# A change to a kernel

A Trainium2 kernel in raw Bass. Each change is traced through the code before it is run; then its result is given, and at the end why.

## The inputs

From the reference program:

~~~python
D_MODEL = 1024
BATCH = 1
SEQ = 512
DEPTH = 1
DEC_BATCH = 8
DEC_SEQ = 1
PAST_LEN = 4096
PAGE_SIZE = 128
D_A = D_MODEL
D_B = D_MODEL
N_MEM = 256
N_XHEADS = 4
D_XHEAD = D_MODEL // N_XHEADS
D_X = N_XHEADS * D_XHEAD
N_BRANCH = 3
K_A = 3
K_B = 31
D_FF = -(-8 * D_MODEL // (3 * 256)) * 256
SPLIT_SIZES = (D_A, D_A, D_A, D_B, D_B, D_X, N_BRANCH * D_MODEL)
D_IN = sum(SPLIT_SIZES)
EPS = 1e-6
kernel_name = "gated_branch_conv_xattn_decoder_step"
_drawn_inputs = setup_inputs
def setup_inputs(seed: int = 0) -> dict:
    key = jax.random.key(seed)
    ks = jax.random.split(key, 32)
    f32 = jnp.float32
    def nrm(k, shape, scale):
        return jax.random.normal(k, shape, f32) * scale
    def gain(k, shape):
        return 1.0 + 0.05 * jax.random.normal(k, shape, f32)
    L = DEPTH
    return {
        "x_prompt": nrm(ks[0], (BATCH, SEQ, D_MODEL), 1.0),
        "x_sample": nrm(ks[1], (DEC_BATCH, DEC_SEQ, D_MODEL), 1.0),
        "mem_prompt": nrm(ks[2], (BATCH, N_MEM, D_MODEL), 1.0),
        "cache_mem_k": nrm(ks[3], (L, DEC_BATCH, N_MEM, N_XHEADS, D_XHEAD), 1.0),
        "cache_mem_v": nrm(ks[4], (L, DEC_BATCH, N_MEM, N_XHEADS, D_XHEAD), 1.0),
        "state_conv_a": nrm(ks[5], (L, DEC_BATCH, K_A - 1, D_A), 1.0),
        "state_conv_b": nrm(ks[6], (L, DEC_BATCH, K_B - 1, D_B), 1.0),
        "norm_mix": gain(ks[7], (L, D_MODEL)),
        "w_in": nrm(ks[8], (L, D_MODEL, D_IN), D_MODEL ** -0.5),
        "b_gate": nrm(ks[9], (L, N_BRANCH * D_MODEL), 0.1),
        "conv_a_w": nrm(ks[10], (L, K_A, D_A), K_A ** -0.5),
        "w_out_a": nrm(ks[11], (L, D_A, D_MODEL), D_A ** -0.5),
        "conv_b_w": nrm(ks[12], (L, K_B, D_B), K_B ** -0.5),
        "conv_b_bias": nrm(ks[13], (L, D_B), 0.1),
        "ln_b_g": gain(ks[14], (L, D_B)),
        "ln_b_b": nrm(ks[15], (L, D_B), 0.1),
        "w_out_b": nrm(ks[16], (L, D_B, D_MODEL), D_B ** -0.5),
        "norm_mem": gain(ks[17], (L, D_MODEL)),
        "w_k": nrm(ks[18], (L, D_MODEL, N_XHEADS, D_XHEAD), D_MODEL ** -0.5),
        "w_v": nrm(ks[19], (L, D_MODEL, N_XHEADS, D_XHEAD), D_MODEL ** -0.5),
        "w_out_x": nrm(ks[20], (L, D_X, D_MODEL), D_X ** -0.5),
        "w_o": nrm(ks[21], (L, D_MODEL, D_MODEL), D_MODEL ** -0.5),
        "norm_ffn": gain(ks[22], (L, D_MODEL)),
        "w_ff_gate": nrm(ks[23], (L, D_MODEL, D_FF), D_MODEL ** -0.5),
        "w_ff_up": nrm(ks[24], (L, D_MODEL, D_FF), D_MODEL ** -0.5),
        "w_ff_down": nrm(ks[25], (L, D_FF, D_MODEL), D_FF ** -0.5),
        "norm_final": gain(ks[26], (D_MODEL,)),
    }
def setup_inputs(seed=0):
    import zlib
    import numpy as np
    out = dict(_drawn_inputs(seed))
    spreads = {}
    factors = {'ln_b_g': 3.178}
    for name, (base, spread) in spreads.items():
        noise = np.random.default_rng([zlib.crc32(name.encode()), seed]).standard_normal(out[name].shape)
        drawn = base * np.exp(spread * noise) if base else spread * noise
        out[name] = __import__('jax').numpy.asarray(drawn.astype(out[name].dtype))
    for name, factor in factors.items():
        out[name] = (out[name] * factor).astype(out[name].dtype)
    return out
~~~

## The kernel

This version passes the check below. Parts that the changes do not touch are left out, as marked.

~~~python
import itertools
from contextlib import ExitStack
import numpy as np
import concourse.bass as bass
from concourse import mybir
P = 128
D = 1024
KT = D // P
TP, TS = 512, 8
TOK = TP + TS
HALF = TOK // 2
N_MEM, NH, DH = 256, 4, 256
# ... lines 13 to 15 left out
CW = 256
HK = KT // 2
EPS = 1e-6
BATCHES = ((0, 2), (2, 4), (4, 7))
PAD = K_B - 1
SLOT = PAD + TOK
# ... lines 22 to 26 left out
(R_CB, R_MIX, R_BG, R_CA, R_CBIAS, R_LNG, R_LNB, R_FFN, R_MEM, R_ALL) = (
    0, 31, 32, 35, 38, 39, 40, 41, 42, 43)
PAR = R_MEM * KT
C_KV, C_B, C_Q, C_CX, C_X, C_BA, C_A, C_GB, C_OB, C_WO, C_F, C_D, C_END = (
    0, 8, 16, 20, 28, 36, 40, 48, 52, 56, 60, 82, 94)
SUB = (*range(C_B + 2), C_CX + 2, C_CX + 4)
def number_uses():
    T, n = {}, 0
    def use(name, count=1):
        nonlocal n
        T[name] = n
        n += count
    use("gm")
    use("mem", 2)
    for c in range(8):
        use(f"kv{c}")
        if 1 <= c <= NH:
            use(f"kt{c - 1}")
# ... lines 45 to 50 stand in the diff
    for h in range(NH):
        use(f"q{h}0")
# ... lines 53 to 74 left out
    use("ctail")
    use("a", 16)
# ... lines 77 to 88 stand in the diff
    use("f", 2 * FT - 4)
    for name in ("d0", "d1", "y0", "d2", "y1", "y2", "d3", "y3", "ms"):
        use(name, 1 if name == "ms" else 2)
    return T
def decoder_step(nc, x_prompt, x_sample, mem_prompt, cache_mem_k, cache_mem_v, state_conv_a,
# ... lines 94 to 99 left out
    T = number_uses()
# ... lines 101 to 105 left out
    woa, wob, wox, wo = (chunks(w[0]) for w in (w_out_a, w_out_b, w_out_x, w_o))
# ... lines 107 to 110 left out
                  for o in (mem_k_out, mem_v_out))
    xs_dram = x_sample.rearrange("s t d -> (s t) d")
# ... lines 113 to 118 stand in the diff
        return -(-off // 32) * 32
    def at(name, shape, dt, off):
        size = 4 * int(np.prod(shape[1:]))
        used[name] = off + size
        return nc.alloc_sbuf_tensor_at(name, shape, dt, offset=base + off)
    CH_B = KT * CW * 4
    o_raw, o_wh, o_wl = 0, 2 * CH_B, 4 * CH_B
    o_bh = 6 * CH_B
    ACTV = KT * TOK
    BIG = 3 * ACTV
    o_bl = o_bh + 4 * BIG
    o_ub = o_bl + 4 * BIG
    o_mg = align(o_ub + 4 * (KT + 1) * SLOT)
# ... lines 132 to 138 left out
    def part(big, n, words=ACTV, inner=TOK, skip=0):
        return big[:, n * ACTV + skip:n * ACTV + skip + words].rearrange("p (k t) -> p k t", t=inner)
    xn = [part(b, 0) for b in (big_h, big_l)]
    br = [part(b, 1) for b in (big_h, big_l)]
    zb = [part(b, 2) for b in (big_h, big_l)]
    mn = [part(b, 1, KT * N_MEM, N_MEM) for b in (big_h, big_l)]
    kT = [part(b, 2, KT * N_MEM, N_MEM) for b in (big_h, big_l)]
    vM = [part(b, 2, 2 * D, D, KT * N_MEM) for b in (big_h, big_l)]
    mid = [b[:, 0:FT * TOK].rearrange("p (k t) -> p k t", t=TOK) for b in (big_h, big_l)]
# ... lines 148 to 157 stand in the diff
    sgf = at("sgf", [P, 2, TOK], f32, o_bl + tail)
    ubyb = at("ubyb", [P, KT + 1, SLOT], f32, o_ub)
    merged = at("merged", [P, KT, TOK], f32, o_mg)
    yA = at("yA", [P, KT, TOK], f32, o_h)
    sgB = at("sgB", [P, KT, TOK], f32, o_h)
# ... lines 163 to 168 stand in the diff
    q_hl = [at(f"q_{n}", [P, 2, TOK], f32r, o_h + 8 * TOK * i) for i, n in enumerate("hl")]
    pt_hl = [at(f"pt_{n}", [P, 2, TP], f32r, o_h + 16 * TOK + 8 * TP * i) for i, n in enumerate("hl")]
    k_st = at("k_st", [P, MA, DH], f32, o_mg)
    v_st = [at("v_st0", [P, MA, DH], f32, o_p2h), at("v_st1", [P, MA, DH], f32, o_mg)]
    o_acc = at("o_acc", [P, 2, 2, DH], f32, o_p2l)
    ln_sum = at("ln_sum", [P, TOK], f32, o_p2l)
    uao = at("uao", [TS + 2, D], f32, o_p2h)
# ... lines 176 to 183 left out
    nrm_t = at("nrm_t", [P, KT, P], f32, o)
# ... lines 185 to 212 left out
    ss, rs_, mx, nb, rsum, rrec = (st[:, a:b] for a, b in ((0, 8), (8, 16), (16, 20), (20, 24), (24, 28), (28, 32)))
# ... lines 214 to 220 left out
    def param(tile, row):
        if isinstance(tile, int):
            return prm[:, row, tile:tile + 1]
        return prm_f[:, bass.ds(tile + row * KT, 1)]
    ctx = ExitStack()
    with ctx:
        acc = [ctx.enter_context(nc.psum_tensor(f"acc{n}", [P, 2, 512], f32)) for n in range(4)]
        def sem(name):
            return ctx.enter_context(nc.semaphore(name))
        acc_done = sem("acc_done")
        acc_read = sem("acc_read")
# ... lines 232 to 238 left out
        row_in = [sem(f"row_in{n}") for n in range(10)]
# ... lines 240 to 244 left out
        table_loaded = sem("table_loaded")
        refined = sem("refined")
# ... lines 247 to 253 stand in the diff
        mv_hi = sem("mv_hi")
        kv_lo = sem("kv_lo")
# ... lines 256 to 297 left out
        z_lo = sem("z_lo")
        m_sum = sem("m_sum")
        m_hi = sem("m_hi")
        m_lo = sem("m_lo")
        x_again = [sem("x_again0"), sem("x_again1")]
# ... lines 303 to 328 left out
            return i * (per_pass // 2) + turn(offset)
        def subtracted(c):
# ... lines 331 to 339 stand in the diff
            return ap.bitcast(f32)
        @block.sync
        def _(sp):
            def load(c, slot, src, col, k0=0, kn=KT):
                if not isinstance(c, int):
                    sp.wait_ge(w_rest[slot], turn(c) * 16 - 16)
                elif c - 2 in SUB:
                    sp.wait_ge(w_sub, subtracted(c - 2))
                elif c >= 2:
                    sp.wait_ge(w_rest[slot], turn(c - 2) * 16)
                sp.dma_start(w_raw[:, slot, 0:kn, :], src[:, k0:k0 + kn, bass.ds(col, CW)]) \
                    .then_inc(w_loaded[slot], 16)
            def rows(n, src):
                count = src.shape[0]
                sp.dma_start(stage[n][0:count, :], src).then_inc(row_in[n], 16)
# ... lines 355 to 357 left out
            sp.dma_start(w_raw[:, 0, 0:HK, :], wk[:, 0:HK, 0:CW]).then_inc(w_first, 16)
            rows(1, mem_prompt[0, P:2 * P, :])
            sp.dma_start(w_raw[:, 0, HK:KT, :], wk[:, HK:KT, 0:CW]).then_inc(w_loaded[0], 16)
            sp.wait_ge(row_in[1], 16)
            load(1, 1, wk, CW)
            sp.wait_ge(w_loaded[0], 16)
# ... lines 364 to 385 left out
            for j in range(8):
                load(C_A + j, j % 2, *((woa, j // 2 * CW) if j % 2 else (win, COL_GATE + BR_A * D + j // 2 * CW)))
            for j in range(4):
                load(C_GB + j, j % 2, win, COL_GATE + BR_B * D + j * CW)
            for j in range(4):
                load(C_OB + j, j % 2, wob, j * CW)
# ... lines 392 to 405 stand in the diff
            sp.dma_start(conv_a_sample[0, :, 0:1, :], state_conv_a[0, :, 1:2, :]).then_inc(stored, 16)
            with sp.Fori(0, FT // 2) as i:
# ... lines 408 to 412 left out
            sp.wait_ge(stored, 16 * 2)
            for s in range(2):
                sp.wait_ge(kv_stored[s], 16 * 4)
            sp.wait_ge(ubo_stored, 32)
            sp.wait_ge(uao_stored, 32)
            for t, scaled, count in ((0, y_dve, 1), (3, y_act, 1), (1, y_dve, 2), (4, y_act, 2), (2, y_dve, 3)):
                sp.wait_ge(scaled, count)
                if t < 4:
                    sp.dma_start(y_prompt[0, t * P:(t + 1) * P, :], y_st[:, t, :]).then_inc(y_out, 16)
                else:
                    sp.dma_start(y_sample.rearrange("s t d -> (s t) d"), ys_st[:, :]).then_inc(y_out, 16)
            sp.wait_ge(y_out, 16 * 5)
        @block.gpsimd
        def _(pool):
            nc.gpsimd.memset(ident[:, :], 0.0).then_inc(ident_made, 1)
            nc.gpsimd.memset(ones[:, 0:4], 1.0 / D).then_inc(const_made, 1)
# ... lines 429 to 440 left out
            for c in range(C_END):
                if c in SUB:
                    if 2 <= c < C_B + 2:
                        pool.wait_ge(acc_done, T[f"kv{c - 2}"] + 1)
                    elif c >= C_B + 2:
                        pool.wait_ge(acc_done, T["c1" if c == C_CX + 2 else f"cx{c - C_CX - 2}"] + (1 if c == C_CX + 2 else 2))
                    for s in range(2):
                        ks = slice(s * HK, (s + 1) * HK)
# ... lines 449 to 457 left out
        def _(act):
            def done(use):
                act.wait_ge(acc_done, use + 1)
            def hi_part(slot):
                for s in range(2):
                    ks = slice(s * HK, (s + 1) * HK)
                    nc.scalar.activation(w_h[:, slot, ks, :], w_raw[:, slot, ks, :], ACT.Copy).then_inc(w_hi, 1)
            def negative(slot):
                nc.scalar.activation(w_l[:, slot, :, :], w_raw[:, slot, :, :], ACT.Copy, scale=-1.0).then_inc(w_neg, 1)
            def split(c, slot, last_use=None):
                act.wait_ge(w_loaded[slot], (c // 2 + 1) * 16)
                if c >= 2:
                    act.wait_ge(hi_used, c - 1)
                hi_part(slot)
                if c not in SUB:
                    done(last_use)
                    negative(slot)
# ... lines 475 to 483 left out
            def parameters(w, row, count, first=0):
                src = w.rearrange("r (t p) -> (r t) p", p=P)
                a = row * KT + first
                act.dma_start(par[a % P:a % P + count, a // P, :], src[first:first + count, :]).then_inc(prow_in, 16)
# ... lines 488 to 493 left out
            def squares(n, rows):
                act.wait_ge(row_in[n], 16)
                act.wait_ge(sumsq, n)
                nc.scalar.activation(junk_norm[0:rows, :], stage[n][0:rows, :], ACT.Square,
                                     accum_out=ss[0:rows, n:n + 1]).then_inc(sumsq, 1)
            def norm_tile(use, dst, cols, rows, src=nrm_t):
                act.wait_ge(acc_read, use + 1)
                nc.scalar.activation(dst[:, :, cols], src[:, :, 0:rows], ACT.Copy).then_inc(nrm_hi, 1)
            squares(0, P)
            act.wait_ge(w_first, 16)
            nc.scalar.activation(w_h[:, 0, 0:HK, :], w_raw[:, 0, 0:HK, :], ACT.Copy).then_inc(w_hi, 1)
            squares(1, P)
            norm_tile(T["mem"], mn[0], slice(0, P), P)
            act.wait_ge(w_loaded[0], 16)
            nc.scalar.activation(w_h[:, 0, HK:KT, :], w_raw[:, 0, HK:KT, :], ACT.Copy).then_inc(w_hi, 1)
            norm_tile(T["mem"] + 1, mn[0], slice(P, 2 * P), P, nrm_2)
            def root(batch):
# ... lines 511 to 520 stand in the diff
                squares(n, P)
            root(1)
            for c in range(8):
# ... lines 524 to 545 stand in the diff
                                         ACT.Copy).then_inc(mv_hi, 1)
                dst = kout if c < 4 else vout
                act.dma_start(dst[:, :, (c % 4) * CW:(c % 4 + 1) * CW], kv_f[:, c % 2, :, :]) \
                    .then_inc(kv_stored[c % 2], 16)
                if 1 <= c <= NH:
                    use = T[f"kt{c - 1}"]
# ... lines 552 to 557 stand in the diff
            act.wait_ge(state_sum, 3)
            for p in range(4):
                u0 = T["b"] + 4 * p
                split(C_B + 2 * p + 1, 1, u0 - 1)
                for j in range(2):
                    done(u0 + j)
                    act.wait_ge(acc_read, u0)
                    nc.scalar.activation(two(sg[:, j, 2:SG]), halves(u0 + j), ACT.Sigmoid).then_inc(b_sig, 1)
                split(C_B + 2 * p + 2, 0, u0 + 1)
                if p >= 2:
                    load_k(0, p - 2)
            def probs_t(h):
                use = T[f"pt{h}"]
                done(use)
                nc.scalar.activation(pt_hl[0][:, :, :], acc[use % 4][:, :, :], ACT.Copy).then_inc(at_hi, 1)
# ... lines 573 to 581 left out
            def q_part(h, j):
# ... lines 583 to 586 left out
                nc.scalar.activation(two(q_hl[0][:, j, :]), halves(use), ACT.Copy).then_inc(q_hi, 1)
# ... lines 588 to 616 left out
            def c_copy(n, use):
                done(use)
                nc.scalar.activation(two(sg[:, n, 2:SG]), halves(use), ACT.Copy).then_inc(c_copied, 1)
# ... lines 620 to 667 left out
            for n in range(KT):
# ... lines 669 to 671 left out
                nc.scalar.activation(br[0][:, n, :], yA[:, n, :], ACT.Copy).then_inc(ba_hi, 1)
# ... lines 673 to 676 left out
            def gate_b(n, use):
# ... lines 678 to 682 left out
                nc.scalar.activation(two(sgB[:, n, :]), halves(use), ACT.Sigmoid,
                                     bias=param(n, R_BG + BR_B)).then_inc(gb_sig, 1)
# ... lines 685 to 695 left out
            def z_hi_part(k):
# ... lines 697 to 699 left out
                nc.scalar.activation(zb[0][:, k, :], ubyb[:, k, 0:TOK], ACT.Copy).then_inc(z_hi, 1)
# ... lines 701 to 714 left out
            for k in range(1, KT):
# ... lines 716 to 719 left out
                if k == 4:
                    split(C_OB, 0, gb + 7)
            z_hi_part(KT - 1)
            gate_b(7, gb + 9)
            for n in range(KT):
                if n % 2 == 0:
                    split(C_OB + n // 2 + 1, (n // 2 + 1) % 2, ob(n) - 3 if n else T["gb"] + 9)
                act.wait_ge(m_sum, n + 1)
# ... lines 728 to 735 stand in the diff
                                     scale=param(n, R_FFN)).then_inc(h_hi, 1)
                if n >= 2:
                    act.wait_ge(h_sum, n - 1)
                nc.scalar.activation(sg[:, n % 2, 0:TOK], h_sb[:, n, :], ACT.Square).then_inc(h_sq, 1)
            def middle(i, u_gate, u_up, root=False):
# ... lines 741 to 746 left out
                for j in range(2):
                    act.wait_ge(acc_read, scaled if root else scaled + j)
                    nc.scalar.activation(sgf[:, j, :], sg[:, j, 0:TOK], ACT.Sigmoid).then_inc(f_sig, 1)
                split_next(i, 2, u_gate + 1)
                for j in range(2):
                    act.wait_ge(acc_read, u_up + (1 + j))
                    nc.scalar.activation(mid_f[0][:, bass.ds(i * (2 * TOK) + j * TOK, TOK)], sg[:, j, 0:TOK],
                                         ACT.Copy).then_inc(f_hi, 1)
# ... lines 755 to 788 left out
            act.wait_ge(refined, 20)
            for y, r in ((y_st[:, 3, :], rfin[:, 3:4]), (ys_st[:, :], rfin[0:TS, 4:5])):
                nc.scalar.activation(y, y, ACT.Copy, scale=r).then_inc(y_act, 1)
        @block.vector
        def _(dve):
            V = nc.vector
            def done(use):
                dve.wait_ge(acc_done, use + 1)
# ... lines 797 to 799 left out
            def step(ins):
                nonlocal steps
                ins.then_inc(refined, 1)
                steps += 1
                dve.wait_ge(refined, steps)
# ... lines 805 to 810 left out
            def mean_rows(batch):
                a, b = BATCHES[batch]
                dve.wait_ge(sumsq, b)
                V.scalar_tensor_tensor(ss[:, a:b], ss[:, a:b], 1.0 / D, ones[:, 4:4 + b - a], ALU.mult, ALU.add) \
                    .then_inc(meansq, 1)
            def refine_rows(batch):
                a, b = BATCHES[batch]
                v, r, t = ss[:, a:b], rs_[:, a:b], t_[:, a:b]
                dve.wait_ge(meansq, batch + 1)
                dve.wait_ge(rootsq, batch + 1)
                step(V.reciprocal(r, r))
                step(V.tensor_tensor(t, r, r, ALU.mult))
                step(V.tensor_tensor(t, t, v, ALU.mult))
                step(V.scalar_tensor_tensor(t, t, -0.5, ssy[:, 0:b - a], ALU.mult, ALU.add))
                step(V.scalar_tensor_tensor(r, t, 0.5, r, ALU.add, ALU.mult))
            def blocks(use, rows):
                return acc[use % 4][:, :, :].rearrange("p b (k r) -> p (b k) r", r=P)[:, :, 0:rows]
# ... lines 828 to 831 left out
            def norm_gain(use, gain_row, rows, buf):
                done(use)
                V.tensor_tensor(buf[:, :, 0:rows], blocks(use, rows),
                                prm[:, gain_row, :].rearrange("p (k r) -> p k r", r=1)
                                .broadcast_to([P, KT, rows]),
                                ALU.mult).then_inc(acc_read, 1)
# ... lines 838 to 843 left out
            bufs = (nrm_t, nrm_2)
            for n in range(2):
                norm_gain(T["mem"] + n, R_MEM, P, bufs[n])
            mean_rows(0)
            for n in range(2):
# ... lines 849 to 863 stand in the diff
                taps, row, samples = (PAD, R_CB, TS // 2) if c < 7 else (K_A - 1, R_CA, TS)
                prod = nrm_t[:, :, 0:samples * taps].rearrange("p k (s j) -> p k s j", j=taps)
                w = prm[:, row:row + taps, :].rearrange("p (s j) k -> p k s j", s=1) \
                    .broadcast_to([P, KT, samples, taps])
                if c > 5:
                    dve.wait_ge(state_sum, c - 5)
                else:
                    dve.wait_ge(nrm_lo, lo_count)
                V.tensor_tensor(prod, blocks(use, samples * taps).rearrange("p k (s j) -> p k s j", j=taps), w,
                                ALU.mult).then_inc(acc_read, 1)
                dve.wait_ge(acc_read, use + 1)
                dst = ysb[:, :, (c - 5) * samples:(c - 4) * samples] if c < 7 else ysa[:, :, :]
                V.tensor_reduce(dst, prod, AX.X, ALU.add).then_inc(state_sum, 1)
            for c in range(8):
# ... lines 878 to 880 left out
                    dve.wait_ge(kv_stored[c % 2], 16 * (c // 2))
                for m in range(2):
# ... lines 883 to 888 stand in the diff
                    dve.wait_ge(kv_hi, c)
                    V.tensor_tensor(kT[1][:, 2 * c - 2:2 * c, :], acc[use % 4][:, :, 0:N_MEM],
                                    f(kT[0][:, 2 * c - 2:2 * c, :]), ALU.subtract).then_inc(acc_read, 1)
                if c == 0:
                    done(T["param"])
# ... lines 894 to 902 stand in the diff
                    dve.wait_ge(mv_hi, c - 3)
                    cols = slice((c - 4) * CW, (c - 3) * CW)
                    V.tensor_tensor(vM[1][:, :, cols], kv_f[:, c % 2, :, :], f(vM[0][:, :, cols]),
                                    ALU.subtract).then_inc(kv_lo, 1)
            prep(7)
# ... lines 908 to 913 stand in the diff
                for k in steps:
                    if not isinstance(tile, int) or tile or k:
                        dve.wait_ge(cv_step, tile * K_B + min(k, K_B))
                    if k == K_B:
                        V.scalar_tensor_tensor(
                            ubyb_f[:, bass.ds(tile * SLOT + TP, TS)], ubyb_f[:, bass.ds(tile * SLOT + (SLOT + PAD + TP), TS)],
# ... lines 920 to 924 left out
                    if k == 0:
                        ins = V.tensor_scalar(y, u, w, param(tile, R_CBIAS), ALU.mult, ALU.add)
                    else:
                        ins = V.scalar_tensor_tensor(y, u, w, y, ALU.mult, ALU.add)
                    ins.then_inc(cv_step, 1)
# ... lines 930 to 953 left out
            def lo_part(use, dst, src, release=1):
# ... lines 955 to 958 left out
                ins = V.tensor_tensor(dst[1], src, f(dst[0]), ALU.subtract)
                if release:
                    ins.then_inc(acc_read, release)
            def q_lo(h, j):
# ... lines 963 to 967 left out
                V.tensor_copy(qrep[:, h % 2, j * P:(j + 1) * P].rearrange("p (s a) -> p s a", a=MA),
                              acc[use % 4][:, 1, HALF - TS:HALF].rearrange("p (s a) -> p s a", a=1)
                              .broadcast_to([P, TS, MA])).then_inc(q_rep, 1)
# ... lines 971 to 982 left out
            def sample_scores(h, u):
                dve.wait_ge(k_loaded[u], 16 * (h + 1))
                dve.wait_ge(acc_read, T[f"qr{h}"] + 1)
                for a in range(u * TS, (u + 1) * TS):
                    ins = V.scalar_tensor_tensor(k_st[:, a, :], k_st[:, a, :], 1.0, qrep[:, h % 2, :],
# ... lines 988 to 1052 left out
            def sample_sum(h):
# ... lines 1054 to 1056 left out
                for a in range(MA):
# ... lines 1058 to 1061 left out
                    if a < 2:
                        ins = V.tensor_scalar(o_, v, p, None, ALU.mult)
                    else:
                        dve.wait_ge(v_step, MA * h + a - 1)
                        ins = V.scalar_tensor_tensor(o_, v, p, o_, ALU.mult, ALU.add)
# ... lines 1067 to 1078 left out
            def sample_lo(h):
                dve.wait_ge(v_hi, h + 1)
                cols = slice(TP, TOK)
# ... lines 1082 to 1180 left out
            for k in range(KT):
                ins = V.tensor_tensor(two(ubyb[:, k, 0:TOK]), two(ubyb[:, k, 0:TOK]), halves(gb), ALU.subtract)
                ins.then_inc(ln_sub, 1)
# ... lines 1184 to 1199 left out
            def z_lo_part(k):
                dve.wait_ge(z_hi, k + 1)
                V.tensor_tensor(zb[1][:, k, :], ubyb[:, k, 0:TOK], f(zb[0][:, k, :]), ALU.subtract) \
                    .then_inc(z_lo, 1)
# ... lines 1204 to 1214 left out
                    gates_read(4)
            z_lo_part(KT - 1)
# ... lines 1217 to 1227 stand in the diff
                V.tensor_tensor(two(sgB[:, n, :]), halves(ob(n)), two(sgB[:, n, :]), ALU.mult) \
                    .then_inc(acc_read, 1 if n else 3)
                dve.wait_ge(acc_read, ob(n) + 1)
# ... lines 1231 to 1239 stand in the diff
                V.scalar_tensor_tensor(hg[1][:, n, :], h_sb[:, n, :], param(n, R_FFN), f(hg[0][:, n, :]),
                                       ALU.mult, ALU.subtract).then_inc(g_lo, 1)
            def h_total(n):
                dve.wait_ge(h_sq, n + 1)
                if n == 0:
                    V.tensor_copy(hsum[:, :], sg[:, 0, 0:TOK]).then_inc(h_sum, 1)
# ... lines 1246 to 1259 stand in the diff
                if n > 1:
                    h_total(n - 2)
# ... lines 1262 to 1270 left out
            def middle(i, u_gate, u_up, gate, up):
# ... lines 1272 to 1282 left out
                for j in range(2):
                    dve.wait_ge(f_hi, i * 2 + (j + 1))
                    cols = bass.ds(i * (2 * TOK) + j * TOK, TOK)
# ... lines 1286 to 1295 left out
            for j in range(2):
                ins = V.tensor_tensor(sg[:, j, 0:TOK], sgf[:, j, :], rms[:, :], ALU.mult)
            ins.then_inc(acc_read, 1)
# ... lines 1299 to 1303 left out
            def rows_out(p, js=(0, 1)):
                for j in js:
                    use = T[f"y{p}"] + j
                    cols = slice((2 * p + j) * P, (2 * p + j + 1) * P)
# ... lines 1308 to 1339 left out
        def _(pe):
            M = nc.tensor
            def free(use):
                if not isinstance(use, int) or use >= 4:
                    pe.wait_ge(acc_read, use - 3)
            def flip(out, src):
                rows = src.shape[0]
                return M.transpose(out, src, ident[0:rows, 0:rows])
# ... lines 1348 to 1355 left out
            def tile_hi(slot, j, use, x, k_at=0, ks=KT, start=True, first_half=None, ready=None, k_first=0):
                out = acc[use % 4]
                cols = slice(j * P, (j + 1) * P)
                for k in range(k_first, ks):
                    if ready is not None:
                        pe.wait_ge(ready[0], ready[1] + k + 1)
                    if first_half is not None and k % HK == 0:
                        pe.wait_ge(w_hi, first_half(k // HK))
# ... lines 1364 to 1369 left out
            def tile_lo(slot, j, use, x, k_at=0, ks=KT, stop=True, loaded=None):
                out = acc[use % 4]
                cols = slice(j * P, (j + 1) * P)
# ... lines 1373 to 1387 left out
            def chunk(c, slot, use, static, x, ready=None, between=None):
                def halves_of(s):
                    if isinstance(c, int):
                        return c * 2 + (s + 1)
                    return c[0] * (2 * c[1]) + (2 * c[2] + s + 1)
                if ready is not None:
                    for j in range(2):
                        free(use + j)
                    for s, j in itertools.product(range(2), range(2)):
                        last = tile_hi(slot, j, static + j, x, k_first=s * HK, ks=(s + 1) * HK,
                                       ready=None if j else ready, first_half=None if j else halves_of)
                else:
                    for j in range(2):
                        free(use + j)
                        last = tile_hi(slot, j, static + j, x, first_half=None if j else halves_of)
                        if between is not None and j == 0:
                            between()
                last.then_inc(hi_used, 1)
                for j in range(2):
                    tile_lo(slot, j, static + j, x, loaded=None if j else c).then_inc(acc_done, 1)
# ... lines 1408 to 1411 left out
            flip(acc[T["gm"] % 4][:, 0, 0:KT], gm_row[:, :]).then_inc(acc_done, 1)
            for n in range(2):
                pe.wait_ge(row_in[n], 16)
                flip8(T["mem"] + n, stage[n], P)
            for n in range(FILL):
                flip(acc[T["kv0"] % 4][:, 0, 0:P], ident[:, :])
# ... lines 1418 to 1428 stand in the diff
                for m in range(2):
                    rows = slice(m * P, (m + 1) * P)
                    for n, k in itertools.product(range(2), range(KT)):
                        if c == 0 and k == 0:
                            pe.wait_ge(nrm_lo if n else nrm_hi, m + 1)
                        if m == 0 and n == 0 and k % HK == 0:
                            pe.wait_ge(w_hi, 2 * c + k // HK + 1)
# ... lines 1436 to 1438 left out
                for m in range(2):
                    rows = slice(m * P, (m + 1) * P)
                    for k in range(KT):
                        if m == 0 and k % HK == 0:
                            pe.wait_ge(w_sub, 2 * c + k // HK + 1)
                        last = M.matmul(acc[use % 4][:, m, 0:CW], mn[0][:, k, rows], w_l[:, c % 2, k, :],
                                        start=False, stop=k == KT - 1)
                last.then_inc(acc_done, 1)
                if 1 <= c <= NH:
# ... lines 1448 to 1454 left out
                    last.then_inc(acc_done, 1)
                if c == 0:
                    free(T["param"])
                    pe.wait_ge(prow_in, 16 * 9)
                    for n in range(3):
                        rows = min(P, PAR - n * P)
# ... lines 1461 to 1466 stand in the diff
            def pairs(t0, c0, xs, ready=None):
                with pe.Fori(0, 2) as i:
                    for j in range(4):
                        if j == 1 and ready is not None:
                            pe.wait_ge(*ready)
                        chunk((i, 4, c0 + j), j % 2, i * 8 + (t0 + 2 * j), t0 + 2 * j, xs[j % 2])
            for j in range(8):
                chunk(C_B + j, j % 2, T["b"] + 2 * j, T["b"] + 2 * j, xn)
            def q_tile(h, j):
                use = T[f"q{h}{j}"]
                free(use)
                tile(h % 2, j, use, xn, c=None if j else C_Q + h).then_inc(acc_done, 1)
            def probs_t(h):
# ... lines 1480 to 1485 left out
                last.then_inc(acc_done, 1)
            def query_rows(h):
# ... lines 1488 to 1493 left out
                last.then_inc(acc_done, 1)
            def out_t(h):
# ... lines 1496 to 1500 left out
                for e in range(2):
                    for m in range(2):
                        cols = slice(h * DH + e * P, h * DH + (e + 1) * P)
# ... lines 1504 to 1506 left out
                last.then_inc(acc_done, 1)
            for h in range(NH):
# ... lines 1509 to 1529 left out
                last.then_inc(acc_done, 1)
            free(T["c0"])
            tile(0, 0, T["c0"], xn, c=C_CX).then_inc(acc_done, 1)
            probs_t(3)
            free(T["c1"])
            tile(0, 1, T["c1"], xn).then_inc(acc_done, 1)
            out_t(3)
            def sample_out(h):
# ... lines 1538 to 1547 left out
                last.then_inc(acc_done, 1)
            def max_rows():
                free(T["sm"])
                pe.wait_ge(sm_step, 1)
                flip(acc[T["sm"] % 4][0:NH, 0, 0:P], p_max).then_inc(sm_flip, 1)
            def max_columns():
                pe.wait_ge(sm_step, 3)
                flip(acc[T["sm"] % 4][:, 1, 0:NH], m_rep[:, :]).then_inc(acc_done, 1)
# ... lines 1556 to 1571 left out
            def mean(use, src):
# ... lines 1573 to 1576 left out
                last.then_inc(acc_done, 1)
# ... lines 1578 to 1581 left out
            chunk(C_GB, 0, gb + 1, gb + 1, xn)
            chunk(C_GB + 1, 1, gb + 3, gb + 3, xn)
            pe.wait_ge(ln_acc, KT - 1)
# ... lines 1585 to 1609 stand in the diff
            chunk(C_F + 1, 1, T["fu"], T["fu"], hg)
            with pe.Fori(1, FT // 2) as i:
                for j in range(2):
                    chunk((i, 2, C_F + j), j, i * 4 + (T["f"] + 2 * j - 4), T["f"] + 2 * j, hg)
            def rows_out(p):
                for j in range(2):
# ... lines 1616 to 1620 left out
                    flip(acc[use % 4][0:TS, 1, 0:P], h_sb[:, n, TP:TOK]).then_inc(acc_done, 1)
            for p in range(4):
                if p == 3:
                    rows_out(2)
                for g, (k0, kn) in enumerate(((0, 8), (8, 8), (16, 6))):
# ... lines 1626 to 1636 left out
                    for j in range(2):
                        last = tile_lo(c % 2, j, T[f"d{p}"] + j, mid, k0, kn, stop=g == 2,
                                       loaded=None if j else c)
                        if g == 2:
                            last.then_inc(acc_done, 1)
# ... lines 1642 to 1649 left out
            for t in range(5):
                rows = P if t < 4 else TS
# ... lines 1652 to 1654 left out
            last.then_inc(acc_done, 1)
# ... lines 1656 to 1677 left out
~~~

## The check

Each version is built for the chip and then run in the instruction-level simulator with its race detector on. The run must end, and the outputs must be finite and agree with the reference within bounds. A version can fail by a data race, a semaphore race, a deadlock, NaN or inf, wrong values, a read of memory that it has not written, or a refusal by the build. The simulator fills memory that was never written with NaN and refuses most reads of bytes that still belong to an earlier tile.

## Change 1, to the kernel above

~~~diff
--- before.py
+++ after.py
@@ -45,6 +45,8 @@
         if c == 0:
             use("param")
         else:
+            if c in (1, 3):
+                use(f"rr{c // 2}")
             use(f"prep{c - 1}")
     use("prep7")
     use("b", 16)
@@ -77,12 +79,7 @@
     use("gb", 10)
     for j in range(4):
         use(f"ob{j}", 2)
-        if j:
-            use(f"xt{j - 1}", 2)
-    for j in range(4):
-        use(f"wo{j}", 2)
-        if j == 0:
-            use("xt3", 2)
+    use("wo", 8)
     use("fg", 2)
     use("r")
     use("fu", 2)
@@ -113,6 +110,7 @@
     sa_dram = state_conv_a[0].rearrange("s j d -> (s j) d")
     sb_dram = state_conv_b[0].rearrange("s j d -> (s j) d")
     SB_ROWS = TS * PAD // 2
+    xt_dram = nc.dram_tensor("xt_scratch", [P, KT, TOK], f32).ap()
     base = -(-nc.sbuf_base // 32) * 32
     used = {}
     def align(off):
@@ -148,10 +146,8 @@
     mid_f = [b[:, 0:FT * TOK] for b in (big_h, big_l)]
     ubo = at("ubo", [PAD + TS, D], f32, o_bh + 4 * (ACTV + 6 * TOK))
     o_p2h, o_p2l = o_bh + 8 * ACTV, o_bl + 8 * ACTV
-    x_st = at("x_st", [P, 4, D], f32, o_bh)
     xT = at("xT", [P, KT, TOK], f32, o_bl)
     nrm_2 = at("nrm_2", [P, KT, P], f32, o_p2h)
-    xs_st = at("xs_st", [TS, D], f32, o_ub + 24 * TOK)
     hsum = at("hsum", [P, TOK], f32, o_p2l + 4 * D)
     tail = 4 * FT * TOK
     rms = at("rms", [P, TOK], f32, o_bh + tail)
@@ -163,6 +159,7 @@
     h_sb = at("h_sb", [P, KT, TOK], f32, o_h)
     stage = [at(f"stage{n}", [P, D], f32, o_ub + 4 * D * n if n < 8 else o_h + 4 * D * (n - 6))
              for n in range(10)]
+    r_rep = at("r_rep", [P, TOK], f32, o_mg)
     par = at("par", [P, 3, P], f32, o_h)
     kv_f = at("kv_f", [P, 2, 2, CW], f32, o_h + 4 * D)
     gm_row = at("gm_row", [KT, P], f32, o_h + 8 * D)
@@ -247,7 +244,8 @@
         sumsq = sem("sumsq")
         meansq = sem("meansq")
         rootsq = sem("rootsq")
-        row_scaled = sem("row_scaled")
+        x_turned = sem("x_turned")
+        x_kept = sem("x_kept")
         nrm_hi = sem("nrm_hi")
         nrm_lo = sem("nrm_lo")
         kv_hi = sem("kv_hi")
@@ -331,9 +329,9 @@
             return 2 * SUB.index(c) + 2
         def ob(n):
             return T[f"ob{n // 2}"] + n % 2
-        def wo_use(n):
-            return T[f"wo{n // 2}"] + n % 2
         z_tmp = [ubyb[:, KT, 0:TOK], sg[:, 0, 0:TOK]]
+        def kept(c, rows):
+            return stage[c + 2][:, 0:KT * rows].rearrange("p (k r) -> p k r", r=rows)
         def two(ap):
             return ap.rearrange("p (h t) -> p h t", h=2)
         def f(ap):
@@ -392,14 +390,9 @@
                 if j in (1, 2):
                     if j == 1:
                         sp.wait_ge(acc_done, T["gb"] + 10)
-                    cols = slice((j - 1) * D // 2, j * D // 2)
-                    for t in range(0, 4, 2):
-                        sp.dma_start(x_st[:, t:t + 2, cols],
-                                     x_prompt[0, t * P:(t + 2) * P, cols].rearrange("(t p) c -> p t c", p=P)) \
-                            .then_inc(x_again[j - 1], 16)
-                if j == 1:
-                    sp.wait_ge(z_lo, KT)
-                    sp.dma_start(xs_st[:, :], xs_dram).then_inc(x_again[0], 16)
+                        sp.wait_ge(x_kept, 16 * 5)
+                    ks = slice((j - 1) * HK, j * HK)
+                    sp.dma_start(xT[:, ks, :], xt_dram[:, ks, :]).then_inc(x_again[j - 1], 16)
             for j in range(4):
                 load(C_WO + j, j % 2, wo, j * CW)
             sp.dma_start(conv_b_sample[0, :, 0:PAD - 1, :], state_conv_b[0, :, 1:PAD, :]).then_inc(stored, 16)
@@ -511,10 +504,15 @@
                 a, b = BATCHES[batch]
                 act.wait_ge(meansq, batch + 1)
                 nc.scalar.activation(rs_[:, a:b], ss[:, a:b], ACT.Sqrt).then_inc(rootsq, 1)
-            def scale_rows(n, batch, rows=P):
-                act.wait_ge(refined, 5 * (batch + 1))
-                nc.scalar.activation(stage[n][0:rows, :], stage[n][0:rows, :], ACT.Copy,
-                                     scale=rs_[0:rows, n:n + 1]).then_inc(row_scaled, 1)
+            def turned(c):
+                use, rows = T[f"prep{c}"], P if c < 4 else TS
+                done(use)
+                nc.scalar.activation(kept(c, rows), acc[use % 4][:, :, :].rearrange("p b (k r) -> p (b k) r", r=P)[:, :, 0:rows],
+                                     ACT.Copy).then_inc(x_turned, 1)
+            def keep(c):
+                rows = P if c < 4 else TS
+                act.wait_ge(x_turned, c + 1)
+                act.dma_start(xt_dram[:, :, c * P:c * P + rows], kept(c, rows)).then_inc(x_kept, 16)
             root(0)
             split(1, 1)
             for n in (2, 3):
@@ -524,22 +522,15 @@
                 use = T[f"kv{c}"]
                 if c >= 1:
                     split(c + 1, (c + 1) % 2, T[f"kv{c - 1}"])
-                if c == 1:
-                    scale_rows(2, 1)
-                    scale_rows(3, 1)
-                if c == 3:
-                    root(2)
+                if 2 <= c < 7:
+                    keep(c - 2)
                 if 2 <= c < 7:
                     rows = P if c < 6 else TS
                     norm_tile(T[f"prep{c - 2}"], xn[0], slice((c - 2) * P, (c - 2) * P + rows), rows)
                 if c == 2:
                     for n in (4, 5, 6):
                         squares(n, TS if n == 6 else P)
-                if c == 3:
-                    scale_rows(4, 2)
-                if c == 4:
-                    scale_rows(5, 2)
-                    scale_rows(6, 2, TS)
+                    root(2)
                 act.wait_ge(acc_read, use + 1)
                 if c >= 4:
                     nc.scalar.activation(vM[0][:, :, (c - 4) * CW:(c - 3) * CW], kv_f[:, c % 2, :, :],
@@ -552,6 +543,8 @@
                     done(use)
                     nc.scalar.activation(kT[0][:, 2 * (c - 1):2 * c, :], acc[use % 4][:, :, 0:N_MEM],
                                          ACT.Copy).then_inc(kv_hi, 1)
+                if 1 <= c < 6:
+                    turned(c - 1)
             def load_k(h, u):
                 act.dma_start(k_st[:, u * TS:(u + 1) * TS, :], kcache[:, u * TS:(u + 1) * TS, h * DH:(h + 1) * DH]) \
                     .then_inc(k_loaded[u], 16)
@@ -728,8 +721,8 @@
                 nc.scalar.activation(br[0][:, n, :], merged[:, n, :], ACT.Copy).then_inc(m_hi, 1)
             for n in range(KT):
                 if n % 2 == 0:
-                    split(C_WO + n // 2 + 1, (n // 2 + 1) % 2, wo_use(n - 1) if n else ob(7))
-                act.wait_ge(acc_read, wo_use(n) + 1)
+                    split(C_WO + n // 2 + 1, (n // 2 + 1) % 2, T["wo"] + n - 1 if n else ob(7))
+                act.wait_ge(acc_read, T["wo"] + n + 1)
                 if n == 0:
                     act.wait_ge(m_lo, KT)
                 nc.scalar.activation(hg[0][:, n, :], h_sb[:, n, :], ACT.Copy,
@@ -849,15 +842,24 @@
                 norm_lo(mn, slice(n * P, (n + 1) * P), P, bufs[n])
             refine_rows(0)
             mean_rows(1)
-            def prep(c, beside=None):
+            def prep(c):
                 nonlocal lo_count
                 use = T[f"prep{c}"]
                 if c < 5:
                     rows = P if c < 4 else TS
+                    if c in (0, 2):
+                        rr, a = T[f"rr{c // 2}"], c * P
+                        done(rr)
+                        count = 2 * P if c == 0 else TOK - a
+                        V.tensor_copy(r_rep[:, a:a + count], acc[rr % 4][:, 0, 0:count]).then_inc(acc_read, 1)
+                        dve.wait_ge(acc_read, rr + 1)
                     dve.wait_ge(nrm_lo, lo_count)
-                    norm_gain(use, R_MIX, rows, nrm_t)
-                    if beside is not None:
-                        beside()
+                    dve.wait_ge(x_turned, c + 1)
+                    done(use)
+                    for k in range(KT):
+                        ins = V.scalar_tensor_tensor(nrm_t[:, k, 0:rows], blocks(use, rows)[:, k, :], param(k, R_MIX),
+                                                     r_rep[:, c * P:c * P + rows], ALU.mult, ALU.mult)
+                    ins.then_inc(acc_read, 1)
                     norm_lo(xn, slice(c * P, c * P + rows), rows, nrm_t)
                     return
                 done(use)
@@ -883,6 +885,9 @@
                     ins = V.tensor_scalar(kv_f[:, c % 2, m, :], acc[use % 4][:, m, 0:CW], rs_[:, m:m + 1], None,
                                           ALU.mult)
                 ins.then_inc(acc_read, 1)
+                if c == 2:
+                    mean_rows(2)
+                    refine_rows(2)
                 if 1 <= c <= NH:
                     use = T[f"kt{c - 1}"]
                     done(use)
@@ -894,9 +899,6 @@
                     V.tensor_copy(prm_f[:, 0:PAR], acc[T["param"] % 4][:, 0, 0:PAR]).then_inc(acc_read, 1)
                     dve.wait_ge(acc_read, T["param"] + 1)
                     refine_rows(1)
-                elif c == 2:
-                    mean_rows(2)
-                    prep(1, beside=lambda: refine_rows(2))
                 else:
                     prep(c - 1)
                 if c >= 4:
@@ -908,6 +910,7 @@
             dve.wait_ge(state_sum, 3)
             V.tensor_tensor(ysb[:, :, :], ysb[:, :, :],
                             prm[:, R_CBIAS, :].rearrange("p (k r) -> p k r", r=1).broadcast_to([P, KT, TS]), ALU.add).then_inc(state_sum, 1)
+            dve.wait_ge(x_kept, 16 * 5)
             V.memset(ubyb[:, 1:KT + 1, 0:PAD], 0.0).then_inc(pads, 1)
             def conv(tile, steps):
                 y = ubyb_f[:, bass.ds(tile * SLOT, TP)]
@@ -1217,11 +1220,6 @@
             def m_lo_part(n):
                 dve.wait_ge(m_hi, n + 1)
                 V.tensor_tensor(br[1][:, n, :], merged[:, n, :], f(br[0][:, n, :]), ALU.subtract).then_inc(m_lo, 1)
-            def x_copy(n):
-                use = T[f"xt{n // 2}"] + n % 2
-                done(use)
-                V.tensor_copy(xT[:, n, 0:TP], acc[use % 4][:, 0, :])
-                V.tensor_copy(xT[:, n, TP:TOK], acc[use % 4][:, 1, 0:TS]).then_inc(acc_read, 1)
             dve.wait_ge(gb_sig, KT)
             for n in range(KT):
                 done(ob(n))
@@ -1231,9 +1229,6 @@
                 V.tensor_tensor(merged[:, n, :], merged[:, n, :], sgB[:, n, :], ALU.add).then_inc(m_sum, 1)
                 if n:
                     m_lo_part(n - 1)
-                if n % 2 and n > 1:
-                    x_copy(n - 3)
-                    x_copy(n - 2)
             m_lo_part(KT - 1)
             def h_low(n):
                 dve.wait_ge(h_hi, n + 1)
@@ -1246,14 +1241,12 @@
                 else:
                     dve.wait_ge(h_sum, n)
                     V.tensor_tensor(hsum[:, :], hsum[:, :], sg[:, n % 2, 0:TOK], ALU.add).then_inc(h_sum, 1)
-            dve.wait_ge(acc_read, T["wo0"])
+            dve.wait_ge(acc_read, T["wo"])
             for n in range(KT):
-                use = wo_use(n)
+                use = T["wo"] + n
                 done(use)
-                if n == 2:
-                    for k in (6, 7):
-                        x_copy(k)
-                    dve.wait_ge(acc_read, T["xt3"] + 2)
+                if n % HK == 0:
+                    dve.wait_ge(x_again[n // HK], 16)
                 V.tensor_tensor(two(h_sb[:, n, :]), halves(use), two(xT[:, n, :]), ALU.add).then_inc(acc_read, 1)
                 if n:
                     h_low(n - 1)
@@ -1418,11 +1411,17 @@
             def prep(c):
                 use = T[f"prep{c}"]
                 free(use)
-                if c < 5:
-                    pe.wait_ge(row_scaled, c + 1)
-                else:
-                    pe.wait_ge(row_in[c + 2], 16)
+                pe.wait_ge(row_in[c + 2], 16)
                 flip8(use, stage[c + 2], (P, P, P, P, TS, SB_ROWS, SB_ROWS, 2 * TS)[c])
+            def row_scales(part):
+                use, (a, b) = T[f"rr{part}"], BATCHES[part + 1]
+                free(use)
+                pe.wait_ge(refined, 5 * (part + 2))
+                for n in range(a, b):
+                    rows = P if n < 6 else TS
+                    last = flip(acc[use % 4][:, 0, (n - a) * P:(n - a) * P + rows],
+                                rs_[0:rows, n:n + 1].broadcast_to([rows, P]))
+                last.then_inc(acc_done, 1)
             for c in range(8):
                 use = T[f"kv{c}"]
                 free(use)
@@ -1461,6 +1460,8 @@
                         last = flip(acc[T["param"] % 4][:, 0, n * P:n * P + rows], par[0:rows, n, :])
                     last.then_inc(acc_done, 1)
                 else:
+                    if c in (1, 3):
+                        row_scales(c // 2)
                     prep(c - 1)
             prep(7)
             pe.wait_ge(nrm_lo, 7)
@@ -1585,25 +1586,10 @@
             mean(gb + 5, ubyb[:, KT, :])
             chunk(C_GB + 2, 0, gb + 6, gb + 6, xn)
             chunk(C_GB + 3, 1, gb + 8, gb + 8, xn)
-            def x_columns(j):
-                for n in (2 * j, 2 * j + 1):
-                    use = T[f"xt{j}"] + n % 2
-                    free(use)
-                    for t in range(4):
-                        flip(acc[use % 4][:, 0, t * P:(t + 1) * P], x_st[:, t, n * P:(n + 1) * P])
-                    flip(acc[use % 4][:, 1, 0:TS], xs_st[:, n * P:(n + 1) * P]).then_inc(acc_done, 1)
             for j in range(4):
                 chunk(C_OB + j, j % 2, T[f"ob{j}"], T[f"ob{j}"], zb, None if j else (z_lo, 0))
-                if j == 1:
-                    pe.wait_ge(x_again[0], 16 * 3)
-                if j == 3:
-                    pe.wait_ge(x_again[1], 16 * 2)
-                if j:
-                    x_columns(j - 1)
             for c in range(4):
-                chunk(C_WO + c, c % 2, T[f"wo{c}"], T[f"wo{c}"], br, None if c else (m_lo, 0))
-                if c == 0:
-                    x_columns(3)
+                chunk(C_WO + c, c % 2, T["wo"] + 2 * c, T["wo"] + 2 * c, br, None if c else (m_lo, 0))
             chunk(C_F, 0, T["fg"], T["fg"], hg, (g_lo, 0))
             pe.wait_ge(h_sum, KT)
             mean(T["r"], hsum)
~~~

### Trace

1. Hunks in order.
- `number_uses`: adds `rr0` before `prep0` and `rr1` before `prep2`; removes `xt0`..`xt3`; `wo` becomes one run of 8.
- `xt_dram`, a DRAM scratch [P, KT, TOK].
- `x_st` and `xs_st` go; `r_rep` [P, TOK] f32 comes at `o_mg`.
- `row_scaled` is replaced by `x_turned` and `x_kept`.
- `wo_use` goes; `kept` is a view over `stage[c + 2]`.
- sync: two loads of `xT` from `xt_dram` after `x_kept` 80.
- ACT: `scale_rows` goes; `turned` and `keep` come; `root(2)` moves to c = 2.
- DVE: `prep` copies PSUM to `r_rep`, then runs eight `scalar_tensor_tensor`; `refine_rows(2)` moves; `x_copy` goes; a wait on `x_kept` stands before the pads memset.
- PE: `row_scales`; `prep` waits on `row_in`; `x_columns` goes.

2. Numbering by hand: gm 0, mem 1-2, kv0 3, param 4, kv1 5, kt0 6, rr0 7, prep0 8, kv2 9, kt1 10, prep1 11, kv3 12, kt2 13, rr1 14, prep2 15, kv4 16, kt3 17, prep3 18, kv5 19, prep4 20, kv6 21, prep5 22, kv7 23, prep6 24, prep7 25, b 26. PE at c = 1 issues kv1, kt0, `row_scales(0)`, `prep(0)`. DVE increments `acc_read` for kv1, kt0, rr0, prep0. At c = 3 both follow kv3, kt2, rr1, prep2. The orders agree, so the new names do not disturb the bank rotation. The tail also agrees: with ob 8 uses and `wo` 8 uses, `T["wo"] + 2 * c` covers n = 0..7.

3. `row_scales`. Part 0 waits `refined` >= 10, which is `refine_rows(0)` and `refine_rows(1)`, the latter run by DVE at c = 0. Part 1 waits 15, and `refine_rows(2)` is now in the c == 2 branch. Columns: part 0 writes 256; part 1 writes 128 + 128 + 8 = 264. DVE copies `count` 256 at a = 0 and 520 - 256 = 264 at a = 256. All sit in one bank of 512 words. The transpose of `rs_[0:rows, n:n + 1].broadcast_to([rows, P])` gives [P, rows] with the row scale along the free dimension. A source may step 0 along the free dimension, and dim 0 still steps one row. This closes.

4. Is there a cycle at c = 2? ACT does `split(3)`, `keep(0)`, `norm_tile(prep0)` (needs `acc_read` 9), squares 4, 5, 6, then `root(2)`, which waits `meansq` 3. DVE reaches `mean_rows(2)` after the kv2 scaling, whose weights were split by ACT at c = 1. `mean_rows(2)` needs `sumsq` 7, given just before `root(2)`. `turned(0)` waits only `acc_done` 9, and PE gets there from `refined` 10. No cycle appears.

5. Do ACT and DVE read one PSUM bank together? `turned(c)` reads `acc[use % 4]`; DVE does `dve.wait_ge(x_turned, c + 1)` before reading the same blocks. The Trainium skill, in its page on PSUM, says that even two reads collide on a bank and quadrant; this wait keeps them apart. Each new vector instruction takes one PSUM tensor and one SBUF tensor, which is legal.

6. `r_rep`: what else lives at `o_mg`? In bytes:
- CH_B = 8 * 256 * 4 = 8192, so `o_bh` = 49152.
- ACTV = 4160 and BIG = 12480, so `o_bl` = 99072 and `o_ub` = 148992.
- PAD = 30, SLOT = 550, so 4 * 9 * 550 = 19800. `o_mg` = align(168792) = 168800.
- `r_rep` is 520 * 4 = 2080 bytes: 168800 to 170880.
- `stage[n]` for n < 8 is at `o_ub + 4 * D * n`. Stage 4 is 165376 to 169472; stage 5 is 169472 to 173568.
So `r_rep` lies over the last 672 bytes of stage 4 and the first 1408 bytes of stage 5, which are the x rows of `prep(2)` and `prep(3)`.

7. Could lifetimes be disjoint? DVE at c = 1, in `prep(0)`, copies to `r_rep[:, 0:256]`, bytes 168800 to 169824: `stage4[856:1024]` and `stage5[0:88]`. The rows in those buffers are still wanted: ACT squares 4 and 5 run at c = 2 after `norm_tile(T["prep0"])` waits `acc_read` 9, hence after this copy. PE transposes stage 4 at c = 3 and stage 5 at c = 4. The lifetimes overlap.

8. Is the copy ordered with the DMAs that fill stages 4 and 5? They increment `row_in[4]` and `row_in[5]`. The printed waits on those are in `squares(4)`, `squares(5)` and PE `prep(2)`, `prep(3)`, all after the copy. Before the copy DVE waits acc_done for rr0, `refined` through its own steps, and `nrm_lo`; these come from rows 0-3 only. `x_turned` is waited on after the copy, and brings only prep0. Sync's row issues for n = 4 and 5 are in the lines left out, so a wait there cannot be excluded, but no printed chain orders the two. The Trainium skill's DMA page says that only the full completion semaphore shows that data has landed. So two writers of the same SBUF bytes, a DMA and a DVE copy, meet without an order.

9. What if left-out lines did order them? If the DMA lands first, the copy replaces `stage4[856:1024]` with scales and PE transposes scales as x. If it lands later, it destroys `r_rep[0:256]`; `mean_rows(2)` needs `sumsq` 7, so it has landed before `prep(1)` reads `r_rep[128:256]`. Later, `turned(3)` writes all 1024 words of stage 5, over `r_rep[384:512]` (bytes 170336 to 170848), and DVE `prep(3)` waits `x_turned` 4 before reading just those. Wrong numbers follow on every schedule.

10. Remaining places. `keep(0..4)` run at c = 2..6, five DMAs, 80 in all; sync waits 80 before reading `xt_dram`, and DVE waits 80 before the pads memset over `ubyb`. `keep` waits `x_turned` before its DMA. `xT` at `o_bl` overlies `xn` low parts, last used by the gate chunks, and sync waits `acc_done` gb + 10. `x_again` reaches 16 per half and DVE waits it at n = 0 and n = 4. These close.

11. Weighing. The numbering, barriers, PSUM sharing and scratch round trip hold. The placement of `r_rep` does not: it shares bytes with stages 4 and 5 while these await their loads and readers. The first meeting is DVE's copy at c = 1 against the row DMAs, with no printed wait between them, so a race report is expected first; wrong values stand behind it if omitted lines happen to order the loads.

Verdict before the run: it fails with a data race (chance of passing: 3 in 100).

### Result

The version failed with a data race.

~~~text
RaceCondition: Single-core race (core 0)
WRITE(r_rep_75) without proper synchronization with prior op WRITE(stage4_69) that updates row_in4 to 16, but this WRITE only waited on row_in4 >= 0. The prior op is SDMA packets on HWDGE queue of SP (qSPDynamicHW) engines 0,1,2,3,4,5,6,7,8,9,10,11,12,13,14,15 (#8 on engine 0).
Prior Instruction I-128 :  SP DMACopy out=[dt.float32@stage4_69_set:[[1024, 128], [1, 1024]]] in=[dt.float32@in_x_prompt_dram_set+262144:[[1024, 128], [1, 1024]]] queue=qSPDynamicHW mode=Copy oob_is_err=True cce_op=AluOpType.bypass single_packet=False ant_dge_precooked=True  update:S[row_in4]+=16
Current Instruction I-1636 : DVE TensorCopy wait:S[acc_done]>=8 out=[dt.float32@r_rep_75_set:[[520, 128], [1, 256]]] in=[dt.float32@acc3_set:[[1024, 128], [1, 256]]]  update:S[acc_read]++1
~~~

## Trying a fix

Steps 6 to 8 found this: `r_rep_75` overlaps `stage4_69`, and the TensorCopy waiting `acc_done` >= 8 has seen `row_in4` only at 0. Extra waits would leave step 9's corruption; `r_rep` needs bytes outside every stage still in use, such as merged's idle last column tile.

~~~diff
--- before.py
+++ after.py
@@ -160,5 +160,5 @@
     stage = [at(f"stage{n}", [P, D], f32, o_ub + 4 * D * n if n < 8 else o_h + 4 * D * (n - 6))
              for n in range(10)]
-    r_rep = at("r_rep", [P, TOK], f32, o_mg)
+    r_rep = at("r_rep", [P, TOK], f32, o_mg + 4 * (ACTV - TOK))
     par = at("par", [P, 3, P], f32, o_h)
     kv_f = at("kv_f", [P, 2, 2, CW], f32, o_h + 4 * D)
~~~

Stage 7 ends at 181760; `r_rep` now spans 183360 to 185440, inside `merged`. Its later tenants, `k_st` and `merged`, come after ACT has waited for `prep4`'s `acc_read`, so lifetimes are disjoint. No count or space total changes. The main risk is a tile placed there by a left-out line, or a hidden fault in the scratch round trip; the traced waits make passing likely. Chance of passing: 82 in 100.

The patched version passed the check.

The run confirms that the move cures the fault in the simulator (the patched version was not run on a chip). It adds no wait and gives up nothing of the change. "Its later tenants, `k_st` and `merged`" leaves out `v_st1`, also placed at `o_mg`. The forecast names a left-out tile as a risk; the pass met no clash.

## Why change 1 failed

The deciding rule, which the message itself shows, is that two writers of the same bytes need an order. Before the change the writers there had one: that version passed, and the printed tiles at `o_mg`, which are `k_st`, `v_st1` and `merged`, come after the stage rows have been turned.

A chip would be harmed. If the load lands first, scales replace x words 856 to 1023 of `stage4` before PE transposes them. If it lands later, it overwrites scales before `prep(1)` reads them (not run).

The trace in hindsight. The forecast was right. Steps 6 to 8 decided it: the byte sum and the missing chain from `row_in[4]` hold, and the message settles step 8's doubt about left-out waits. One detail in step 8 does not match the printed lines: "Before the copy DVE waits" on "`nrm_lo`". In `prep(0)`, `dve.wait_ge(nrm_lo, lo_count)` stands after the copy; this does not alter the finding.

Step 9's second overlap, `turned(3)` over `r_rep[384:512]`, recounts correctly to 170336 to 170848 and is absent from the patched version. Step 10 named the sync and DVE waits on `x_kept`, but not ACT's later `load_k` into `k_st`, over the stage bytes that `keep` reads. ACT reaches it at p = 2 after waiting `acc_read`, which DVE raises that far after its own `x_kept` wait; the patched version passed with no further wait there.

To carry over. When a change adds a buffer at a fixed offset, add up its byte range against every buffer sharing that region, and for each overlap find the waits that put every use of what one buffer holds, its load included, before the next write of the other, in either order.
